# A change to a kernel

A Trainium2 kernel in Tile for eight cores. Each change is traced through the code before it is run; then its result is given, and at the end why.

## The inputs

From the reference program:

~~~python
D_MODEL = 1024
BATCH = 1
SEQ = 1024
DEPTH = 2
GRID_W = 64
CTX_LEN = 256
N_FOURIER_GROUPS = 4
FOURIER_GROUP_DIM = D_MODEL // 8
FOURIER_WIDTH = N_FOURIER_GROUPS * FOURIER_GROUP_DIM
N_SGU_HEADS = 4
SGU_HEAD_DIM = D_MODEL // 8
SGU_WIDTH = N_SGU_HEADS * SGU_HEAD_DIM
CHUNK = 128
EVEN_IN_WIDTH = FOURIER_WIDTH + 2 * SGU_WIDTH
EVEN_OUT_WIDTH = FOURIER_WIDTH + SGU_WIDTH
NA_HEADS = 16
NA_HEAD_DIM = D_MODEL // NA_HEADS
WIN_H = 8
WIN_W = 16
D_FF = 2816
CONV_W = 3
N_MOD = 6
EPS = 1e-6
NEG_INF = -1e30
N_EVEN = (DEPTH + 1) // 2
N_ODD = DEPTH // 2
kernel_name = "hybrid_fourier_sgu_natten_dit"
_drawn_inputs = setup_float32
def setup_float32(seed: int = 0) -> dict:
    key = jax.random.key(0)
    ks = jax.random.split(key, 24)
    nrm = jax.random.normal
    D = D_MODEL
    return {
        "x": nrm(ks[0], (BATCH, SEQ, D), jnp.float32),
        "c": nrm(ks[1], (BATCH, D), jnp.float32),
        "ctx": nrm(ks[2], (BATCH, CTX_LEN, D), jnp.float32),
        "c_ctx": nrm(ks[3], (D,), jnp.float32),
        "norm1_g": 1.0 + 0.1 * nrm(ks[4], (DEPTH, D), jnp.float32),
        "norm2_g": 1.0 + 0.1 * nrm(ks[5], (DEPTH, D), jnp.float32),
        "ada_w": 0.5 * D ** -0.5 * nrm(ks[6], (DEPTH, D, N_MOD * D), jnp.float32),
        "ada_b": 0.02 * nrm(ks[7], (DEPTH, N_MOD * D), jnp.float32),
        "even_w_in": D ** -0.5 * nrm(ks[8], (N_EVEN, D, EVEN_IN_WIDTH), jnp.float32),
        "even_w_s": CHUNK ** -0.5 * nrm(ks[9], (N_EVEN, N_SGU_HEADS, CHUNK, CHUNK), jnp.float32),
        "even_b_s": 1.0 + 0.1 * nrm(ks[10], (N_EVEN, N_SGU_HEADS, CHUNK), jnp.float32),
        "even_w_out": EVEN_OUT_WIDTH ** -0.5 * nrm(ks[11], (N_EVEN, EVEN_OUT_WIDTH, D), jnp.float32),
        "odd_w_qkv": D ** -0.5 * nrm(ks[12], (N_ODD, D, 3 * D), jnp.float32),
        "odd_q_g": 1.0 + 0.1 * nrm(ks[13], (N_ODD, NA_HEAD_DIM), jnp.float32),
        "odd_k_g": 1.0 + 0.1 * nrm(ks[14], (N_ODD, NA_HEAD_DIM), jnp.float32),
        "odd_rpb": 0.1 * nrm(ks[15], (N_ODD, NA_HEADS, 2 * WIN_H - 1, 2 * WIN_W - 1), jnp.float32),
        "odd_w_o": D ** -0.5 * nrm(ks[16], (N_ODD, D, D), jnp.float32),
        "ffn_w_up": D ** -0.5 * nrm(ks[17], (DEPTH, D, 2 * D_FF), jnp.float32),
        "ffn_conv_w": CONV_W ** -0.5 * nrm(ks[18], (DEPTH, CONV_W, D_FF), jnp.float32),
        "ffn_conv_b": 0.02 * nrm(ks[19], (DEPTH, D_FF), jnp.float32),
        "ffn_w_down": D_FF ** -0.5 * nrm(ks[20], (DEPTH, D_FF, D), jnp.float32),
    }
def setup_float32(seed=0):
    import zlib
    import numpy as np
    out = dict(_drawn_inputs(seed))
    spreads = {}
    factors = {'ctx': 2.769,
     'even_b_s': 3.456,
     'odd_q_g': 8.0,
     'odd_k_g': 8.0,
     'odd_rpb': 29.066,
     'ffn_conv_b': 8.0}
    for name, (base, spread) in spreads.items():
        noise = np.random.default_rng([zlib.crc32(name.encode()), seed]).standard_normal(out[name].shape)
        drawn = base * np.exp(spread * noise) if base else spread * noise
        out[name] = __import__('jax').numpy.asarray(drawn.astype(out[name].dtype))
    for name, factor in factors.items():
        out[name] = (out[name] * factor).astype(out[name].dtype)
    return out
def setup_inputs():
    return {k: jnp.asarray(v).astype(jnp.bfloat16) for k, v in setup_float32(0).items()}
~~~

## The kernel

This version passes the check below. Parts that the changes do not touch are left out, as marked.

~~~python
import math
from contextlib import ExitStack
import ml_dtypes
import numpy as np
import concourse.bass as bass
from concourse import mybir
from concourse.kernels.custom_comms.operand import DstId, remote_transfer
from concourse.libnrt import (
    PhysicalAddress,
    get_dma_mask_from_physical,
    logical_to_physical_core_id,
)
BF = mybir.dt.bfloat16
F32 = mybir.dt.float32
AF = mybir.ActivationFunctionType
ALU = mybir.AluOpType
AX = mybir.AxisListType
ALL = ("core_a", "core_b", "hbm")
PAIR = ("core_a", "core_b")
G8 = [list(range(8))]
EPS = 1e-6
NEG = -1e30
def input_shard_spec():
    return {
        "even_w_s": (None, PAIR, None, None),
        "even_b_s": (None, PAIR, None),
        "odd_rpb": (None, ALL, None, None),
        "ffn_conv_w": (None, None, "hbm"),
        "ffn_conv_b": (None, "hbm"),
        "ffn_w_down": (None, "hbm", None),
    }
OFFB = [0, 8, 24, 32]
ROW0 = [0, 4]
def host_tables():
# ... lines 35 to 46 left out
    ang = 2 * np.pi * (np.outer(l, l) % 256) / 256
    t["dftc"] = np.stack([np.cos(ang) / 16.0, -np.sin(ang) / 16.0], 1).reshape(2, 128, 512).astype(bf).copy()
    blk = np.zeros((128, 128), np.float32)
    blk[:64, :64] = 1
# ... lines 51 to 53 left out
    for B in range(4):
# ... lines 55 to 59 left out
    for r in range(8):
# ... lines 61 to 68 left out
        if r < 7:
            mk[r, :, 12 + r + 1] = 1
    t["masks"] = mk
    nm = np.full((8, 128, 12, 32), NEG, np.float32)
    for R in range(2):
        for B in range(4):
            for ri in range(8):
                for ci in range(16):
# ... lines 77 to 82 left out
                    nm[R * 4 + B, ci * 8 + ri][ok] = 0
    t["nmask"] = nm.reshape(8, 128, 384).transpose(1, 0, 2).astype(bf).copy()
    return t
def phys_of(arm, r):
    return logical_to_physical_core_id(arm.logical - arm.logical % 8 + r, arm.node_id_4 & 1, trn_type="TRN2")
def kernel(tc, ins, outs):
    nc = tc.nc
    T = {k: nc.inline_tensor(v, name="tbl_" + k) for k, v in host_tables().items()}
    with (
        tc.sbuf_pool(name="sb", bufs=1) as sb,
        tc.sbuf_pool(name="wk", bufs=2) as wk,
        tc.psum_pool(name="ps", bufs=1) as pp,
        tc.tile_pool(name="dr", bufs=1, space=bass.MemoryType.DRAM) as dr,
    ):
        with tc.manual_schedule(engines={mybir.EngineType.Activation}):
            body(tc, nc, ins, outs, T, sb, wk, pp, dr)
def body(tc, nc, ins, outs, T, sb, wk, pp, dr):
    def big(name):
        return pp.tile([128, 1024], F32, name=name, tag="big", bufs=3)
    def sm(name, dt=F32):
        return pp.tile([128, 512 if dt == F32 else 1024], dt, name=name, tag="sm", bufs=2)
    cur = [None]
    def tl(shape, dt, name, **kw):
        return cur[0].tile(shape, dt, name=name, **kw)
    def tp(shape, dt, name, **kw):
        return sb.tile(shape, dt, name=name, **kw)
    def after(inst, gate, sync=True):
        if gate is not None:
            c = mybir.DependencyClass.Sync if sync else mybir.DependencyClass.NoSync
            tc.add_manual_dep(inst.ins, gate.ins.name, mybir.DependencyInfo(c, mybir.DependencyReason.DATA), reason="order of loads")
        return inst
    mm = nc.tensor.matmul
    pid = nc.sync.partition_id()
# ... lines 116 to 123 left out
    s1a = ExitStack()
    cur[0] = s1a.enter_context(tc.sbuf_pool(name="s1a", bufs=1))
    rFl = tl([128, 8, 130], BF, "rFl")
    rFc = tl([128, 8, 34], BF, "rFc")
# ... lines 128 to 142 left out
    def load_ada(i, gate=None):
        src = ins["ada_w"][i].rearrange("(k p) n -> p k n", p=128)
        ts = tp([128, 8, 256], BF, f"adas{i}", tag="adas")
        tr = tp([128, 8, 512], BF, f"adar{i}", tag="adar")
        def do_s():
            after(nc.sync.dma_start(out=ts[:], in_=src[:, :, bass.ds(pid * 256, 256)]), gate)
        def do_r():
            for h in range(2):
                after(nc.sync.dma_start(out=tr[:, 4 * h:4 * h + 4, :], in_=src[:, 4 * h:4 * h + 4, bass.ds(pid * 512 + 2048, 512)]), gate)
        return (ts, tr), do_s, do_r
    adaw = [None, None]
    adaw[0], do_s, do_r = load_ada(0)
# ... lines 155 to 159 left out
    zp = tl([30, 128], BF, "zp")
    nc.gpsimd.memset(zp[:], 0.0)
    nc.sync.dma_start(out=zp[:, 48:79], in_=ins["odd_rpb"][0].rearrange("h d c -> (h d) c"))
    win = tl([128, 8, 3, 128], BF, "win")
# ... lines 164 to 173 left out
    z2 = tl([128, 736], BF, "z2")
    nc.gpsimd.memset(z2[:], 0.0)
    scr1 = dr.tile([30, 128], BF, name="scr1")
    nc.sync.dma_start(out=scr1[:], in_=zp[:])
    scr2 = dr.tile([128, 736], BF, name="scr2")
    nc.sync.dma_start(out=scr2[:], in_=z2[:])
    s2 = scr2[:]
# ... lines 181 to 185 left out
    bsb = tl([128, 128], BF, "bsb")
    nc.sync.dma_start(out=bsb[:], in_=ins["even_b_s"][0][0:1, :].to_broadcast([128, 128]))
    masks = tp([128, 24], F32, "masks")
    nc.sync.dma_start(out=masks[:], in_=T["masks"][bass.ds(pid, 1), :, :].rearrange("a p n -> (a p) n"))
    def load_sq(name, src, ks, t=None, gate=None):
        if t is None:
            t = tp([128, 8, 1024], BF, name, tag="wsq")
        s = src.rearrange("(k p) n -> p k n", p=128)
        for k in ks:
            after(nc.sync.dma_start(out=t[:, k:k + 2, :], in_=s[:, k:k + 2, :]), gate)
        return t
    wout = load_sq("wout", ins["even_w_out"][0], (4, 6))
    xo = tl([128, 1024], BF, "xo")
# ... lines 199 to 207 left out
        for B in range(4):
# ... lines 209 to 218 left out
    def wup_tile(i, j0):
        pool, tag, bufs = (sb, "wupa", 2) if j0 < 4 else (wupb[0], "wupb", 4)
        return pool.tile([128, 8, 2, 256], BF, name=f"wup{i}_{j0}", tag=tag, bufs=bufs)
    def load_up(i, j0, gate=None):
        s = ins["ffn_w_up"][i].rearrange("(k p) n -> p k n", p=128)
        n = min(2, 11 - j0) * 128
        t = wup_tile(i, j0)
        for gv in range(2):
            after(nc.sync.dma_start(out=t[:, :, gv, 0:n], in_=s[:, :, bass.ds(par * 1408 + gv * 2816 + j0 * 128, n)]), gate)
        return t
    def load_dn(i, gate=None):
        dn = tp([128, 11, 1024], BF, f"wdn{i}", tag="wdn")
        s = ins["ffn_w_down"][i].rearrange("(j p) n -> p j n", p=128)
        for j0, j1 in ((0, 3), (3, 6), (6, 9), (9, 11)):
            after(nc.sync.dma_start(out=dn[:, j0:j1, :], in_=s[:, j0:j1, :]), gate)
        return dn
    ones = tp([128, 128], BF, "ones")
    nc.gpsimd.memset(ones[:], 1.0)
    epst = tp([128, 1], F32, "epst")
    nc.gpsimd.memset(epst[:], EPS)
    vec0 = tp([128, 144], F32, "vec0")
    vec1 = tp([128, 72], F32, "vec1")
# ... lines 241 to 252 left out
    def pair_send(sem, dst, src):
        for arm in tc.SwitchCoreId([mybir.EngineType.Pool], n=128):
            me = arm.logical % 8
            ps, pd = phys_of(arm, me), phys_of(arm, me ^ 1)
            pa = PhysicalAddress.from_phys(pd)
            cc.remote_dma_fused([
                remote_transfer(
                    dst_ids=[DstId(rid=pa.rid, pnc=pa.pnc)],
                    dma_engine_mask=get_dma_mask_from_physical(ps, pd),
                    remote_sem=sem.sem, src=src, dst=dst,
                )
            ])
    def exch(dst, src):
        sem = sems.pop()
        pair_send(sem, dst, src)
        cc.wait_inc(sem, 16, acquire=[dst])
    def bcast(dst, src):
        sem = sems.pop()
        inc = cc.remote_dma_broadcast_einops(dst, src, remote_sem=sem, repeat="R p f -> S p R f")
        return cc.wait_inc(sem, inc, acquire=[dst])
    def a2a(dst, src):
        sem = sems.pop()
        inc = cc.remote_dma_broadcast_einops(dst[:], src[:], remote_sem=sem, rearrange="R p S f -> S p R f")
        return cc.wait_inc(sem, inc, acquire=[dst[:]])
    mods = [tp([128, 2, 48], F32, f"mod{i}") for i in range(2)]
    As = [[tp([128, 2, 8], F32, f"A{i}_{n}") for n in range(2)] for i in range(2)]
    def ada_mm(i, part, mloc, o):
        nm, base = (2, 0) if part == 0 else (4, 2)
        p = sm(f"pada{i}{part}")
        for m in range(nm):
            for k in range(8):
                mm(p[:, 2 * m:2 * m + 2], lhsT=adaw[i][part][:, k, m * 128:(m + 1) * 128], rhs=svec[:, k, :], start=(k == 0), stop=(k == 7))
        nc.vector.tensor_copy(mloc[:, o:o + nm, :], p[:, 0:2 * nm].rearrange("p (m v) -> p m v", v=2))
    def ada_put(i, part, e):
        nm, base = (2, 0) if part == 0 else (4, 16)
        b = vec0[:, 48 + 48 * i + base:48 + 48 * i + base + 8 * nm].rearrange("p (r m) -> p r m", r=8)
        for v in range(2):
            o = mods[i][:, v, base:base + 8 * nm].rearrange("p (r m) -> p r m", r=8)
            nc.vector.tensor_tensor(o, e.rearrange("p r (m v) -> p r m v", v=2)[:, :, :, v], b, op=ALU.add)
    def ada_A(i, n):
        a = As[i][n]
        sc = mods[i][:, :, 8 + 24 * n:16 + 24 * n]
        g = vec0[:, 16 + 16 * n + 8 * i:24 + 16 * n + 8 * i]
        nc.vector.tensor_scalar(a[:], sc, 1.0, None, op0=ALU.add)
        return nc.vector.tensor_tensor(a[:], a[:], g.unsqueeze(1).to_broadcast([128, 2, 8]), op=ALU.mult)
    def sh(i, n, v):
        return mods[i][:, v, 24 * n:24 * n + 8]
    def gate(i, n, v):
        return mods[i][:, v, 16 + 24 * n:24 + 24 * n]
    mls = tl([128, 2, 2], F32, "mls")
    ada_mm(0, 0, mls, 0)
# ... lines 304 to 309 left out
    def rows_norm(i):
        nc.scalar.activation(rst[:, i:i + 1], ss[:, i:i + 1], AF.Ln, bias=epst[:], scale=1.0 / 1024)
        nc.scalar.activation(rst[:, i:i + 1], rst[:, i:i + 1], AF.Exp, scale=-0.5)
        nc.vector.tensor_scalar(xn[:, i, :], xhf[:, i, :], rst[:, i:i + 1], None, op0=ALU.mult)
    for i in range(5):
        junk = wk.tile([128, 1024], BF, name="junk", tag="qrr")
# ... lines 316 to 320 left out
    for k in range(8):
# ... lines 322 to 324 left out
        for a, b, v, on_act in ((0, 512, 0, k % 2), (512, 640, 1, 1 - k % 2)):
            if on_act:
                nc.scalar.activation(hT[:, k, a:b], p[:, a:b], AF.Identity, scale=A0[0][:, v, k:k + 1], bias=sh(0, 0, v)[:, k:k + 1])
            else:
                nc.vector.tensor_scalar(hT[:, k, a:b], p[:, a:b], A0[0][:, v, k:k + 1], sh(0, 0, v)[:, k:k + 1], op0=ALU.mult, op1=ALU.add)
    pf = big("pf")
    for k in range(8):
        for a, b in ((0, 512), (512, 640)):
            mm(pf[:, a:b], lhsT=win[:, k, 0, :], rhs=hT[:, k, a:b], start=(k == 0), stop=(k == 7))
    fT = tl([128, 640], BF, "fT", tag="fT")
    nc.vector.tensor_copy(fT[:], pf[:, 0:640])
    pv = big("pv")
    for i in range(5):
        for k in range(8):
            mm(pv[:, i * 128:(i + 1) * 128], lhsT=hT[:, k, i * 128:(i + 1) * 128], rhs=win[:, k, 2, :], start=(k == 0), stop=(k == 7))
    pu = big("pu")
    for a, b in ((0, 512), (512, 640)):
        for k in range(8):
# ... lines 343 to 350 left out
    vss = tl([128, 5], F32, "vss")
    nc.vector.tensor_reduce(vss[:], vsq[:], axis=AX.X, op=ALU.add)
    nc.scalar.activation(vss[:], vss[:], AF.Ln, bias=epst[:], scale=1.0 / 128)
    vr = tl([128, 5], F32, "vr")
    nc.scalar.activation(vr[:], vss[:], AF.Exp, scale=-0.5)
    vc = tl([128, 5, 128], BF, "vc")
    nc.vector.tensor_tensor(vc[:], vg[:], vr[:].unsqueeze(2).to_broadcast([128, 5, 128]), op=ALU.mult)
    fcs = tl([128, 5, 256], BF, "fcs")
    for i0 in (0, 2, 4):
# ... lines 360 to 367 left out
    nc.vector.tensor_copy(wsT[:], p[:, 0:128])
    pF = big("pF")
    for q in range(2):
        for i in range(4):
# ... lines 372 to 375 left out
    for i in range(4):
        mm(pFc[:, 256:257], lhsT=fcs[:, i, 0:128], rhs=alt[:], start=(i == 0), stop=(i == 3))
    pS = big("pS")
    for i in range(5):
        mm(pS[:, i * 128:(i + 1) * 128], lhsT=vc[:, i, :], rhs=wsT[:], start=True, stop=True)
# ... lines 381 to 384 left out
    for t in (Gl, Gc, Fl, Fc):
        nc.gpsimd.memset(t[:], 0.0)
    S_ = tl([128, 512], F32, "S_")
    nc.scalar.copy(S_[:], pF[:, 512:1024])
    nc.vector.tensor_tensor(Fl[:, 0:4, 1:129], pF[:, 0:512].rearrange("p (s w) -> p s w", w=128), S_[:].rearrange("p (s w) -> p s w", w=128), op=ALU.add)
    def rev(t, start, dims):
        a = t[:, 0:512]
        return bass.AP(a.tensor, a.offset + start, [list(a.ap[0])] + dims)
    nc.vector.tensor_tensor(Fl[:, 4, 2:129], rev(pF, 511, [[-1, 127]]), rev(S_, 511, [[-1, 127]]), op=ALU.subtract)
    nc.vector.tensor_tensor(Fl[:, 5:8, 1:129], rev(pF, 384, [[-128, 3], [-1, 128]]), rev(S_, 384, [[-128, 3], [-1, 128]]), op=ALU.subtract)
    nc.scalar.copy(Fl[:, 4, 1:2], pFc[:, 256:257])
    nc.scalar.copy(Fc[:, :, 1:33], pFc[:, 0:256].rearrange("p (s w) -> p s w", w=32))
    for t, w in ((Fl, 128), (Fc, 32)):
        nc.gpsimd.tensor_copy(t[:, 1:8, 0:1], t[:, 0:7, w:w + 1])
        nc.gpsimd.tensor_copy(t[:, 0:7, w + 1:w + 2], t[:, 1:8, 1:2])
    a2a(rFl, Fl)
    a2a(rFc, Fc)
    sg = tl([128, 5, 128], F32, "sg", tag="vsq")
    nc.vector.tensor_tensor(sg[:], pS[:, 0:640].rearrange("p (a b) -> p a b", b=128), bsb[:].unsqueeze(1).to_broadcast([128, 5, 128]), op=ALU.add)
    gg = tl([128, 640], BF, "gg", tag="fT")
    nc.vector.tensor_tensor(gg[:], sg[:].rearrange("p a b -> p (a b)"), uT[:], op=ALU.mult)
    for t, w, base in ((Gl, 128, 0), (Gc, 32, 512)):
        n = 4 * w
        for hf in range(2):
            src = gg[:, base:base + n]
            m = masks[:, hf:hf + 1]
            s4 = src.rearrange("p (s w) -> p s w", w=w)
            nc.vector.tensor_scalar(t[:, 4 * hf:4 * hf + 4, 1:w + 1], s4, m, None, op0=ALU.mult)
            if hf == 0:
                nc.vector.tensor_scalar(t[:, 1:5, 0:1], s4[:, :, w - 1:w], m, None, op0=ALU.mult)
                nc.vector.tensor_scalar(t[:, 0:3, w + 1:w + 2], s4[:, 1:4, 0:1], m, None, op0=ALU.mult)
            else:
                nc.vector.tensor_scalar(t[:, 5:8, 0:1], s4[:, 0:3, w - 1:w], m, None, op0=ALU.mult)
                nc.vector.tensor_scalar(t[:, 3:7, w + 1:w + 2], s4[:, :, 0:1], m, None, op0=ALU.mult)
# ... lines 419 to 433 left out
    for k in range(8):
        nc.tensor.transpose(p[:, k * 128:(k + 1) * 128], xo[:, k * 128:(k + 1) * 128], ident[:])
    nc.scalar.copy(xT[:, :, 1:129], p[:].rearrange("p (k n) -> p k n", n=128))
    p = sm("pxc", BF)
    for k in range(8):
        nc.tensor.transpose(p[:, k * 34:(k + 1) * 34], xc[:, k * 128:(k + 1) * 128], ident[0:34, 0:34])
        nc.tensor.transpose(p[:, 512 + k * 2:512 + (k + 1) * 2], xh[:, k * 128:(k + 1) * 128], ident[0:2, 0:2])
    nc.scalar.copy(xT[:, :, 130:164], p[:, 0:272].rearrange("p (k n) -> p k n", n=34))
    hv = p[:, 512:528].rearrange("p (k n) -> p k n", n=2)
    nc.scalar.copy(xT[:, :, 0:1], hv[:, :, 0:1])
    nc.scalar.copy(xT[:, :, 129:130], hv[:, :, 1:2])
    aT = tl([128, 8, 164], BF, "aT")
    for o, (rl, rc) in ((4, (rGl, rGc)), (0, (rFl, rFc))):
        vl = rl[:].rearrange("p (g e) f -> p g e f", e=2)
        vcx = rc[:].rearrange("p (g e) f -> p g e f", e=2)
        nc.vector.tensor_tensor(aT[:, o:o + 4, 0:130], vl[:, :, 0, :], vl[:, :, 1, :], op=ALU.add)
        aT_done = nc.vector.tensor_tensor(aT[:, o:o + 4, 130:164], vcx[:, :, 0, :], vcx[:, :, 1, :], op=ALU.add)
    def fm_stats(sq, W, nm, outs_, col=False):
        p = sm("pst" + nm)
        for k in range(8):
            mm(p[:, 0:W], lhsT=ones[:], rhs=sq[:, k, :], start=(k == 0), stop=(k == 7))
        if col:
            for k in range(8):
                mm(p[:, W:W + 1], lhsT=sq[:, k, 0:128], rhs=ones[:, 0:1], start=(k == 0), stop=(k == 7))
            W += 1
        lv = wk.tile([128, 164], F32, name="lv", tag="lv", bufs=1)
        nc.scalar.activation(lv[:, 0:W], p[:, 0:W], AF.Ln, bias=epst[:], scale=1.0 / 1024)
        for dst, a, b in outs_:
            nc.scalar.activation(dst, lv[:, a:b], AF.Exp, scale=-0.5)
    def halo_fix(dst, nsh, k0, k1, cols):
        for c, mc, v in cols:
            nc.vector.scalar_tensor_tensor(dst[:, k0:k1, c], dst[:, k0:k1, c], masks[:, mc:mc + 1], nsh[:, v, mc - 2, k0:k1], op0=ALU.mult, op1=ALU.add)
    def make_nsh(i, nm):
        nsh = tp([128, 2, 2, 8], F32, nm)
        for v in range(2):
            for e in range(2):
                nc.gpsimd.tensor_scalar(nsh[:, v, e, :], sh(i, 1, v), masks[:, 20 + e:21 + e], -1.0, op0=ALU.mult, op1=ALU.mult)
        return nsh
    def proj_res(i, w, a, W, segs, x, h, hp, rv, nsh, cols, nm):
        nv = len(segs)
        sq = tl([128, 8, W], BF, "sq" + nm, tag="sq")
        for v in range(nv):
            nc.gpsimd.tensor_copy(h[:, :, W + v], sh(i, 1, v))
        for m0 in range(0, 8, 2):
            p = big("py" + nm)
            for m in (m0, m0 + 1):
                c = (m - m0) * 512
                for k in (4, 5, 6, 7, 0, 1, 2, 3):
                    mm(p[:, c:c + W], lhsT=w[:, k, m * 128:(m + 1) * 128], rhs=a[:, k, :], start=(k == 4), stop=(k == 3))
            for m in (m0, m0 + 1):
                c = (m - m0) * 512
                for s0, s1, v, _ in segs:
                    nc.vector.scalar_tensor_tensor(x[:, m, s0:s1], p[:, c + s0:c + s1], gate(i, 0, v)[:, m:m + 1], x[:, m, s0:s1], op0=ALU.mult, op1=ALU.add)
                    nc.scalar.activation(h[:, m, s0:s1], x[:, m, s0:s1], AF.Identity, scale=As[i][1][:, v, m:m + 1])
                nc.gpsimd.tensor_tensor(sq[:, m, :], x[:, m, :], x[:, m, :], op=ALU.mult)
            if m0 in (2, 6):
                halo_fix(h, nsh, m0 - 2, m0 + 2, cols)
                f = lambda t: t[:, m0 - 2:m0 + 2, :].rearrange("p a b -> p (a b)")
                exch(f(hp), f(h))
        fm_stats(sq, W, nm, [(rv[:, 0, :], 0, W)])
        for c, mc, v in cols:
            nc.vector.tensor_scalar(rv[:, 0, c:c + 1], rv[:, 0, c:c + 1], masks[:, mc:mc + 1], masks[:, mc + 18:mc + 19], op0=ALU.mult, op1=ALU.add)
        exch(rv[:, 1, :], rv[:, 0, :])
    seg0 = [(0, 130, 0, 0), (130, 164, 1, 130)]
# ... lines 498 to 509 left out
    wb = ExitStack()
    wupb[0] = wb.enter_context(tc.sbuf_pool(name="wupb", bufs=1, reuse_waits="tile"))
    s2a = wb.enter_context(tc.sbuf_pool(name="s2a", bufs=1, reuse_waits="tile"))
    hall = [s2a.tile([128, 8, 2, 160], BF, name=f"hall{i}", tag=f"hall{i}") for i in range(4)]
    rvall = s2a.tile([128, 8, 161], F32, name="rvall")
    xbr = s2a.tile([128, 8, 16], F32, name="xbr")
    rO = s2a.tile([128, 8, 130], BF, name="rO")
    hpar1 = s2a.tile([128, 8, 131], BF, name="hpar1")
    rv1 = s2a.tile([128, 2, 130], F32, name="rv1")
    rs1 = s2a.tile([128, 1024], BF, name="rs1")
    PC = [(0, 512), (512, 768), (768, 1024)]
    obuf = [dr.tile([8, 128, b - a], BF, name=f"obuf{a}") for a, b in PC]
    shared = [e0[1], rs0] + hall + [rvall, xbr, rO, hpar1, rv1, rs1] + obuf
    cur[0] = s1b.enter_context(tc.sbuf_pool(name="s1b", bufs=1, reuse_waits="tile"))
    def ffn_up(i, W, segs, hown, hpar, rv, wup, act, hook):
        nv = len(segs)
        WW = W + nv
        P = {}
        w3 = tp([128, 11], F32, f"w3_{i}")
        nc.vector.tensor_tensor(w3[:], vec2[:, 33 * i:33 * i + 11], vec2[:, 33 * i + 11:33 * i + 22], op=ALU.add)
        nc.vector.tensor_tensor(w3[:], w3[:], vec2[:, 33 * i + 22:33 * i + 33], op=ALU.add)
        def part(j, b):
            h = (hown, hpar)[b]
            p = P[j]
            for gv in range(2):
                o = gv * 512 + b * WW
                for k in range(8):
                    last = mm(p[:, o:o + WW], lhsT=wup[j // 2][:, k, gv, (j % 2) * 128:(j % 2) * 128 + 128], rhs=h[:, k, :], start=(k == 0), stop=(k == 7))
            return last
        pend = []
        def evac(j):
# ... lines 541 to 545 left out
            bb = wk.tile([128, 4], F32, name="bb", bufs=3)
            nc.vector.tensor_scalar(bb[:, 0:nv], p[:, W:WW], w3[:, j:j + 1], cb, op0=ALU.mult, op1=ALU.add)
            nc.vector.tensor_copy(bb[:, 2:2 + nv], p[:, 512 + W:512 + WW])
            T_ = wk.tile([128, 2, W], F32, name="Tt", tag="wA", bufs=3)
            nc.vector.tensor_tensor(T_[:], gp[:, :, 0:W], rv[:], op=ALU.mult)
            t = wk.tile([128, 2, W - 2], F32, name="ct", tag="qrr")
            nc.scalar.mul(t[:], T_[:, :, 0:W - 2], w_[0])
            U = wk.tile([128, 2, W - 2], BF, name="Ut", tag="wC")
            nc.vector.tensor_tensor(U[:], vp[:, :, 1:W - 1], rv[:, :, 1:W - 1], op=ALU.mult)
            nc.vector.scalar_tensor_tensor(t[:], T_[:, :, 1:W - 1], w_[1], t[:], op0=ALU.mult, op1=ALU.add)
            nc.vector.scalar_tensor_tensor(t[:], T_[:, :, 2:W], w_[2], t[:], op0=ALU.mult, op1=ALU.add)
            if pend:
                fin(*pend.pop())
            pend.append((j, t, U, bb))
        def fin(j, t, U, bb):
            s = wk.tile([128, 2, W - 2], BF, name="st", tag="wD")
            for a, b, v in segs:
                nc.scalar.activation(s[:, :, a:b], t[:, :, a:b], AF.Silu, bias=bb[:, v:v + 1])
                nc.vector.scalar_tensor_tensor(act[:, j, :, a:b], U[:, :, a:b], bb[:, 2 + v:3 + v], s[:, :, a:b], op0=ALU.add, op1=ALU.mult)
        def second(j):
            last = part(j, 1)
            hook(j, last)
            evac(j)
        for j in range(11):
            P[j] = big(f"pup{i}")
            part(j, 0)
            if j == 2:
# ... lines 573 to 581 left out
    def build_bias(gate_):
        after(nc.sync.dma_start(out=nmask[:], in_=T["nmask"][:, :, :]), gate_)
        for h in range(2):
            for R in range(2):
                for B in range(4):
                    base = s2.offset + (h * 4 + B) * 16 * 736 + (11 - 4 * R) * 32
                    src = bass.AP(s2.tensor, base, [[736, 16], [-32, 8], [1, 384]])
                    after(nc.sync.dma_start(out=bias[:, h, R * 4 + B, :], in_=src), gate_)
    def add_mask(h):
        for t in range(0, 8, 4):
            nc.vector.tensor_tensor(bias[:, h, t:t + 4, :], bias[:, h, t:t + 4, :], nmask[:, t:t + 4, :], op=ALU.add)
    wqkv = tp([128, 8, 3, 128], BF, "wqkv")
    blk = tp([128, 128], BF, "blk")
# ... lines 595 to 626 left out
    for v in range(2):
        nc.gpsimd.tensor_copy(sh1[:, :, v], sh(1, 0, v))
        nc.gpsimd.tensor_copy(shb[:, :, v, :], sh(1, 0, v).unsqueeze(2).to_broadcast([128, 8, 128]))
    pb = sm("pb")
    for i in range(2):
# ... lines 632 to 637 left out
    nc.vector.tensor_copy(bqk[:], pb[:, 0:4])
    bvt = tp([128, 2, 128], F32, "bvt")
    nc.vector.tensor_copy(bvt[:], pb[:, 128:384].rearrange("p (v d) -> p v d", v=2))
    nc.scalar.preload_act_table_set("natural_log_exp_and_others")
    ps0 = tl([128, 8, 162], BF, "ps0")
    seg1 = [(0, 130, 0, 0), (130, 162, 1, 130)]
    x2 = tp([128, 8, 162], F32, "x2", tag="adar")
    hqt = tp([128, 8, 160], BF, "hq", tag="hpar0")
    hq = [hqt[:, 2 * i:2 * i + 2, :] for i in range(4)]
    sq = tl([128, 8, 162], BF, "sqb", tag="sq")
    A1 = As[1]
    def dn_send(m0):
        f = lambda t: t[:, m0:m0 + 2, :].rearrange("p a b -> p (a b)")
        exch(f(rs0), f(ps0))
    def dn_recv(m0):
        for m in (m0, m0 + 1):
            for s0, s1, v, _ in seg1:
                nc.vector.scalar_tensor_tensor(x2[:, m, s0:s1], rs0[:, m, s0:s1], gate(0, 1, v)[:, m:m + 1], x1[:, m, s0 + 1:s1 + 1], op0=ALU.mult, op1=ALU.add)
            for a, b, v, oa in ((0, 128, 0, 0), (130, 162, 1, 128)):
                nc.scalar.activation(hq[m // 2][:, m % 2, oa:oa + b - a], x2[:, m, a:b], AF.Identity, scale=A1[0][:, v, m:m + 1])
            nc.gpsimd.tensor_tensor(sq[:, m, :], x2[:, m, :], x2[:, m, :], op=ALU.mult)
        i = m0 // 2
        bcast(hall[i][:].rearrange("p r a b -> p r (a b)"), hq[i].rearrange("p a b -> p (a b)"))
    for m0 in range(0, 8, 2):
        p = big("pdn0")
        for m in (m0, m0 + 1):
            c = (m - m0) * 512
            for j in range(11):
                mm(p[:, c:c + 324], lhsT=wdn0[:, j, m * 128:(m + 1) * 128], rhs=act0[:, j].rearrange("p b w -> p (b w)"), start=(j == 0), stop=(j == 10))
        for m in (m0, m0 + 1):
            c = (m - m0) * 512
            nc.scalar.copy(ps0[:, m, :], p[:, c + 162:c + 324])
            for s0, s1, v, _ in seg1:
                nc.vector.scalar_tensor_tensor(x1[:, m, s0 + 1:s1 + 1], p[:, c + s0:c + s1], gate(0, 1, v)[:, m:m + 1], x1[:, m, s0 + 1:s1 + 1], op0=ALU.mult, op1=ALU.add)
        dn_send(m0)
        if m0:
            dn_recv(m0 - 2)
    dn_recv(6)
    rvq = tp([128, 161], F32, "rvq")
    ordered = ExitStack()
    ordered.enter_context(tc.manual_schedule(engines={mybir.EngineType.PE, mybir.EngineType.DVE}))
    pk, pkc, pq = big("pk"), sm("pkc"), big("pq")
    def qk_mm(k):
        hh = hall[k // 2][:, :, k % 2, :]
        st, sp = (k == 0), (k == 7)
        for a in range(2):
            mm(pk[:, a * 512:(a + 1) * 512], lhsT=wqkv[:, k, 1, :], rhs=hh[:, 4 * a:4 * a + 4, 0:128], start=st, stop=sp)
        mm(pkc[:, 0:256], lhsT=wqkv[:, k, 1, :], rhs=hh[:, :, 128:160], start=st, stop=sp)
        for a in range(2):
            mm(pq[:, a * 512:(a + 1) * 512], lhsT=wqkv[:, k, 0, :], rhs=hh[:, 4 * a:4 * a + 4, 0:128], start=st, stop=sp)
    for k in range(4):
        qk_mm(k)
    fm_stats(sq, 162, "b", [(rvq[:, 0:128], 0, 128), (rvq[:, 128:161], 130, 163)], col=True)
    bcast(rvall[:], rvq[:])
    xb = tp([128, 8, 2], F32, "xb")
    nc.vector.tensor_copy(xb[:, :, 0:1], x2[:, :, 0:1])
    nc.vector.tensor_copy(xb[:, :, 1:2], x2[:, :, 127:128])
    bcast(xbr[:], xb[:].rearrange("p k e -> p (k e)"))
    for k in range(4, 8):
        qk_mm(k)
    s1b.close()
    s2_ = ExitStack()
    cur[0] = s2_.enter_context(tc.sbuf_pool(name="s2", bufs=1, reuse_waits="tile"))
    qk = tl([128, 2304], BF, "qk", tag="qk")
    qh = qk[:, 0:1024].rearrange("p (a b c r) -> p a b c r", a=2, b=4, c=16)
    kh = qk[:, 1024:2304]
    hctx = tl([128, 4, 2, 256], BF, "hctx", tag="hctx")
    for i in range(4):
        nc.gpsimd.tensor_copy(hctx[:, i].rearrange("p a (r c) -> p a r c", r=8), hall[i][:, :, :, 128:160].rearrange("p r a c -> p a r c"))
    vctx = tl([128, 2, 128], BF, "vctx")
    pvv = big("pvv")
    def v_mm(*Rs):
        for R in Rs:
            for k in range(8):
                mm(pvv[:, R * 128:(R + 1) * 128], lhsT=hall[k // 2][:, R, k % 2, 0:128], rhs=wqkv[:, k, 2, :], start=(k == 0), stop=(k == 7))
    Vw = [tl([128, 4, 128], BF, f"Vw{B}") for B in range(4)]
    def v_win(B):
        p = sm("pvw")
        for e in range(2):
            mm(p[:, 0:512], lhsT=sel[:, B, e, :], rhs=vsb[:].rearrange("p (i e) d -> p e i d", e=2)[:, e], start=(e == 0), stop=(e == 1))
        nc.scalar.copy(Vw[B][:].rearrange("p i d -> p (i d)"), p[:, 0:512])
    gq, gk = vec1[:, 70:71], vec1[:, 71:72]
    gqk = tl([128, 1], F32, "gqk")
    nc.vector.scalar_tensor_tensor(gqk[:], gq, 0.125, gk, op0=ALU.mult, op1=ALU.mult)
    rl = lambda a: rvall[:, 4 * a:4 * a + 4, 0:128]
    segs = [(pkc, 0, 256, bqk[:, 3:4], 1024, rvall[:, :, 128:160]), (pk, 0, 512, bqk[:, 2:3], 0, rl(0)), (pk, 512, 512, bqk[:, 2:3], 512, rl(1)),
            (pq, 0, 512, bqk[:, 0:1], None, rl(0)), (pq, 512, 512, bqk[:, 0:1], None, rl(1))]
    Q = {}
    def sA(i):
        ps, a, n, b_, o, rvv = segs[i]
        kr = wk.tile([128, 512], F32, name="kr", tag="wA", bufs=3)
        r_ = rvv.shape[1]
        nc.vector.tensor_tensor(kr[:, 0:n].rearrange("p (r c) -> p r c", r=r_), ps[:, a:a + n].rearrange("p (r c) -> p r c", r=r_), rvv, op=ALU.mult)
        sq_ = wk.tile([128, 512], BF, name="qsq", tag="wC")
        nc.scalar.activation(sq_[:, 0:n], kr[:, 0:n], AF.Square, bias=b_)
        Q[i] = [kr, sq_, None]
    def sB(i):
        n = segs[i][2]
        p = sm("pqs")
        mm(p[:, 0:n], lhsT=blk[:], rhs=Q[i][1][:, 0:n], start=True, stop=True)
        rr = wk.tile([128, 512], F32, name="qrr")
        nc.scalar.activation(rr[:, 0:n], p[:, 0:n], AF.Ln, bias=epst[:], scale=1.0 / 64)
        nc.scalar.activation(rr[:, 0:n], rr[:, 0:n], AF.Exp, scale=-0.5)
        Q[i][2] = rr
    def sC(i):
        ps, a, n, b_, o, _ = segs[i]
        kr, _, rr = Q[i]
        if o is not None:
            nc.vector.scalar_tensor_tensor(kh[:, o:o + n], kr[:, 0:n], b_, rr[:, 0:n], op0=ALU.add, op1=ALU.mult)
        else:
            R = a // 512
            eng = nc.gpsimd if R else nc.vector
            eng.tensor_scalar(kr[:], kr[:], b_, gqk[:], op0=ALU.add, op1=ALU.mult)
            v4 = lambda x: x.rearrange("p (r b c) -> p r b c", b=4, c=16)
            for B in range(4):
                eng.tensor_tensor(qh[:, R, B].rearrange("p c r -> p r c"), v4(kr[:])[:, :, B, :], v4(rr[:])[:, :, B, :], op=ALU.mult)
    onef = tl([1, 1], F32, "onef")
    nc.gpsimd.memset(onef[:], 1.0)
    rvc = tl([1, 256], F32, "rvc", tag="oT")
    nc.gpsimd.tensor_copy(rvc[:].rearrange("p (r c) -> p r c", r=8), rvall[0:1, :, 128:160])
    rcol = tl([128, 2], F32, "rcol")
    v_mm(0, 1)
    sA(0)
    sA(1)
    v_mm(2)
    sB(0)
    sA(2)
    v_mm(3)
    prc = sm("prc")
    for a in range(2):
        mm(prc[:, a:1 + a], lhsT=rvc[0:1, a * 128:(a + 1) * 128], rhs=onef[:], start=True, stop=True)
    sB(1)
    sC(0)
    sA(3)
    v_mm(4)
    sB(2)
    sC(1)
    v_mm(5)
    sA(4)
    sC(2)
    sB(3)
    v_mm(6, 7)
    vsb = tl([128, 8, 128], BF, "vsb", tag="oT")
    for R in range(8):
        nc.vector.scalar_tensor_tensor(vsb[:, R, :], pvv[:, R * 128:(R + 1) * 128], rvall[:, R, 160:161], bvt[:, 0, :], op0=ALU.mult, op1=ALU.add)
    sC(3)
    sB(4)
    pvc = sm("pvc")
    for a in range(2):
        for k in range(8):
            mm(pvc[:, a * 128:(a + 1) * 128], lhsT=hctx[:, k // 2, k % 2, a * 128:(a + 1) * 128], rhs=wqkv[:, k, 2, :], start=(k == 0), stop=(k == 7))
    nc.vector.tensor_copy(rcol[:], prc[:, 0:2])
    for e in range(2):
        nc.vector.scalar_tensor_tensor(vctx[:, e, :], pvc[:, e * 128:(e + 1) * 128], rcol[:, e:e + 1], bvt[:, 1, :], op0=ALU.mult, op1=ALU.add)
    sC(4)
    k4 = kh[:, 0:1024].rearrange("p (r c) -> p r c", c=64)
    units = [(R, B, h) for R in range(2) for B in range(4) for h in range(2)]
    NU = len(units)
    SP, PE_, PT, DEN, NM, OS = {}, {}, {}, {}, {}, {}
    first = []
    sbuf2 = [big("psc0"), big("psc1")]
    pvo = big("pvo")
    pob = pvo[:, 512:576].bitcast(BF)
    def a_scores(u):
        if u >= NU:
            return
        R, B, h = units[u]
        h0, h1 = 64 * h, 64 * h + 64
        q_ = qh[h0:h1, R, B].rearrange("p c r -> p (c r)")
        p = SP[u] = sbuf2[u % 2]
        mm(p[:, 128:512], lhsT=ident[:], rhs=bias[:, h, R * 4 + B, :], start=True, stop=False)
        mm(p[:, 128:512], lhsT=q_, rhs=k4[h0:h1, ROW0[R]:ROW0[R] + 12, OFFB[B]:OFFB[B] + 32], start=False, stop=True)
        mm(p[:, 512:768], lhsT=q_, rhs=kh[h0:h1, 1024:1280], start=True, stop=True)
    def a_max(u):
        if u >= NU:
            return
        NM[u] = wk.tile([128, 1], F32, name="nm", bufs=3)
        nc.vector.tensor_reduce(NM[u][:], SP[u][:, 128:768], axis=AX.X, op=ALU.max, negate=True)
    def a_exp(u):
        if u >= NU:
            return
        if u % 2 == 0:
            DEN[u // 2] = wk.tile([128, 2], F32, name="den", bufs=3)
        PE_[u] = wk.tile([128, 640], BF, name="pe_", tag="wD")
        nc.scalar.activation(PE_[u][:], SP[u][:, 128:768], AF.Exp, bias=NM[u][:], accum_out=DEN[u // 2][:, u % 2:u % 2 + 1])
    def a_trans(u):
        if u >= NU:
            return
        pt = sm("pt", BF)
        for t in range(5):
            nc.tensor.transpose(pt[:, t * 128:(t + 1) * 128], PE_[u][:, t * 128:(t + 1) * 128], ident[:])
        PT[u] = wk.tile([128, 5, 128], BF, name="pT", bufs=3)
        nc.vector.tensor_copy(PT[u][:, 0:2, :].rearrange("p a b -> p (a b)"), pt[:, 0:256])
        PT[u, 1] = pt
    def a_copy(u):
        if u < NU:
            nc.scalar.copy(PT[u][:, 2:5, :].rearrange("p a b -> p (a b)"), PT[u, 1][:, 256:640])
    def a_pv(j):
        R, B, _ = units[2 * j]
        for h in range(2):
            h0, h1 = 64 * h, 64 * h + 64
            for t in range(5):
                rhs = Vw[B][:, R + t, h0:h1] if t < 3 else vctx[:, t - 3, h0:h1]
                i_ = mm(pvo[:, h0:h1], lhsT=PT[2 * j + h][:, t, :], rhs=rhs, start=(t == 0), stop=(t == 4))
        first.append(i_)
    def a_osb(j):
        nc.vector.reciprocal(DEN[j][:], DEN[j][:])
        OS[j] = wk.tile([128, 128], BF, name="osb")
        nc.vector.tensor_tensor(OS[j][:].rearrange("p (h d) -> p h d", h=2), pvo[:, 0:128].rearrange("p (h d) -> p h d", h=2), DEN[j][:].unsqueeze(2).to_broadcast([128, 2, 64]), op=ALU.mult)
    def a_po(j):
        nc.tensor.transpose(pob[:, 0:128], OS[j][:], ident[:])
        return pob
    def a_oT(j, po):
        R, B, _ = units[2 * j]
        nc.vector.tensor_copy(
            oT[:, 4 * R:4 * R + 4, 1:129].rearrange("p s (e b c) -> p s e b c", e=2, b=4)[:, :, :, B, :],
            po[:, 0:128].rearrange("p (c s e) -> p s e c", s=4, e=2),
        )
    a_scores(0)
    a_max(0)
    a_scores(1)
    a_max(1)
    a_exp(0)
    for B in range(4):
        v_win(B)
    oT = tl([128, 8, 130], BF, "oT", tag="oT")
    nc.gpsimd.memset(oT[:], 0.0)
    for i in range(NU + 1):
        a_scores(i + 2)
        if i < NU:
            a_exp(i + 1)
        a_max(i + 2)
        if i < NU:
            a_trans(i)
            a_copy(i)
        if i % 2 == 1 and i > 2:
            j = (i - 3) // 2
            po = a_po(j)
            a_oT(j, po)
        if i % 2 == 0 and i >= 2:
            a_pv(i // 2 - 1)
            a_osb(i // 2 - 1)
    po = a_po(NU // 2 - 1)
    a_oT(NU // 2 - 1, po)
    ordered.close()
    S = {"first": first[0]}
    g_ = S["first"]
    wo = load_sq("wo", ins["odd_w_o"][0], (4, 6, 0, 2), gate=g_)
    for j0 in (4, 6, 8):
        wup1.append(load_up(1, j0, g_))
    nc.vector.tensor_copy(oT[:, 1:8, 0:1], oT[:, 0:7, 128:129])
    nc.vector.tensor_copy(oT[:, 0:7, 129:130], oT[:, 1:8, 1:2])
    a2a(rO, oT)
    x3 = tp([128, 8, 130], F32, "x3", tag="adas")
    nc.gpsimd.tensor_copy(x3[:, :, 1:129], x2[:, :, 0:128])
    xv = xbr[:].rearrange("p r (k e) -> p k r e", e=2)
    for e, col, m0 in ((1, 0, 4), (0, 129, 12)):
        t = wk.tile([128, 8, 8], F32, name="hx")
        nc.gpsimd.tensor_tensor(t[:], xv[:, :, :, e], masks[:, m0:m0 + 8].unsqueeze(1).to_broadcast([128, 8, 8]), op=ALU.mult)
        nc.vector.tensor_reduce(x3[:, :, col], t[:], axis=AX.X, op=ALU.add)
    seg3 = [(0, 130, 0, 0)]
    hown1 = tp([128, 8, 131], BF, "hown1", tag="hown")
    proj_res(1, wo, rO, 130, seg3, x3, hown1, hpar1, rv1, make_nsh(1, "nsh1"), [(0, 2, 0), (129, 3, 0)], "c")
    nc.scalar.preload_act_table_set("silu_and_others")
    act1 = tp([128, 11, 2, 128], BF, "act1", tag="xT")
    def hook1(j, last):
        if j == 0:
            wup1.append(load_up(1, 10, last))
            st0["wdn1"] = load_dn(1, last)
    ffn_up(1, 130, [(0, 128, 0)], hown1, hpar1, rv1, wup1, act1, hook1)
    gx = tp([128, 2, 1024], F32, "gx", tag="adar")
    g2b, xr = gx[:, 0], gx[:, 1]
    for k0 in (0, 4):
        p = sm("pg2")
        for k in range(k0, k0 + 4):
            dg = wk.tile([128, 128], BF, name="dg")
            nc.gpsimd.tensor_scalar(dg[:], ident[:], gate(1, 1, 0)[:, k:k + 1], None, op0=ALU.mult)
            mm(p[:, (k - k0) * 128:(k - k0 + 1) * 128], lhsT=ones[:], rhs=dg[:], start=True, stop=True)
        nc.scalar.copy(g2b[:, k0 * 128:(k0 + 4) * 128], p[:, 0:512])
    xhi = s2a.tile([128, 8, 128], BF, name="xhi", tag="hall0")
    xlo = s2a.tile([128, 8, 128], BF, name="xlo", tag="hall1")
    nc.gpsimd.tensor_copy(xhi[:], x3[:, :, 1:129])
    nc.gpsimd.tensor_tensor(xlo[:], x3[:, :, 1:129], xhi[:], op=ALU.subtract)
    for k0 in (0, 4):
        p = sm("pxr")
        for k in range(k0, k0 + 4):
            c = (k - k0) * 128
            mm(p[:, c:c + 128], lhsT=xhi[:, k, :], rhs=ident[:], start=True, stop=False)
            mm(p[:, c:c + 128], lhsT=xlo[:, k, :], rhs=ident[:], start=False, stop=True)
        nc.scalar.copy(xr[:, k0 * 128:(k0 + 4) * 128], p[:, 0:512])
    ps1 = s2a.tile([128, 1024], BF, name="ps1", tag="hall2")
    z1 = tl([128, 1024], F32, "z1", tag="qk")
    orow = s2a.tile([128, 1024], BF, name="orow", tag="hall3")
    for i, (a, b) in enumerate(PC):
        p = big("pdn1")
        n = b - a
        for e in (1, 0):
            for j in range(11):
                mm(p[:, e * 512:e * 512 + n], lhsT=act1[:, j, e, :], rhs=st0["wdn1"][:, j, a:b], start=(j == 0), stop=(j == 10))
            if e == 1:
                nc.vector.tensor_tensor(ps1[:, a:b], p[:, 512:512 + n], g2b[:, a:b], op=ALU.mult)
                exch(rs1[:, a:b], ps1[:, a:b])
            else:
                nc.vector.tensor_tensor(z1[:, a:b], p[:, 0:n], g2b[:, a:b], op=ALU.mult)
                nc.vector.tensor_tensor(z1[:, a:b], z1[:, a:b], xr[:, a:b], op=ALU.add)
        nc.vector.tensor_tensor(orow[:, a:b], z1[:, a:b], rs1[:, a:b], op=ALU.add)
        sem = sems.pop()
        inc = cc.remote_dma_broadcast_einops(obuf[i][:].rearrange("r p f -> (r p) f"), orow[:, a:b], remote_sem=sem, repeat="R p f -> S (R p) f")
# ... lines 946 to 951 left out
~~~

## The check

Each version is built for the chip and then run in the instruction-level simulator with its race detector on. The run must end, and the outputs must be finite and agree with the reference within bounds. A version can fail by a data race, a semaphore race, a deadlock, NaN or inf, wrong values, a read of memory that it has not written, or a refusal by the build. The simulator fills memory that was never written with NaN and refuses most reads of bytes that still belong to an earlier tile. Tile gives a tile its slot at its first write; tiles of one tag take their slots in the order in which the code first writes them, while other ready work may be reordered; a deadlock over slots is found when the kernel is built.

## Change 1, to the kernel above

~~~diff
--- before.py
+++ after.py
@@ -778,26 +778,20 @@
     sB(3)
     v_mm(6, 7)
     vsb = tl([128, 8, 128], BF, "vsb", tag="oT")
-    for R in range(8):
-        nc.vector.scalar_tensor_tensor(vsb[:, R, :], pvv[:, R * 128:(R + 1) * 128], rvall[:, R, 160:161], bvt[:, 0, :], op0=ALU.mult, op1=ALU.add)
-    sC(3)
-    sB(4)
     pvc = sm("pvc")
     for a in range(2):
         for k in range(8):
             mm(pvc[:, a * 128:(a + 1) * 128], lhsT=hctx[:, k // 2, k % 2, a * 128:(a + 1) * 128], rhs=wqkv[:, k, 2, :], start=(k == 0), stop=(k == 7))
-    nc.vector.tensor_copy(rcol[:], prc[:, 0:2])
-    for e in range(2):
-        nc.vector.scalar_tensor_tensor(vctx[:, e, :], pvc[:, e * 128:(e + 1) * 128], rcol[:, e:e + 1], bvt[:, 1, :], op0=ALU.mult, op1=ALU.add)
-    sC(4)
+    sC(3)
+    def v_row(*Rs):
+        for R in Rs:
+            nc.vector.scalar_tensor_tensor(vsb[:, R, :], pvv[:, R * 128:(R + 1) * 128], rvall[:, R, 160:161], bvt[:, 0, :], op0=ALU.mult, op1=ALU.add)
     k4 = kh[:, 0:1024].rearrange("p (r c) -> p r c", c=64)
     units = [(R, B, h) for R in range(2) for B in range(4) for h in range(2)]
     NU = len(units)
     SP, PE_, PT, DEN, NM, OS = {}, {}, {}, {}, {}, {}
     first = []
     sbuf2 = [big("psc0"), big("psc1")]
-    pvo = big("pvo")
-    pob = pvo[:, 512:576].bitcast(BF)
     def a_scores(u):
         if u >= NU:
             return
@@ -826,19 +820,19 @@
         pt = sm("pt", BF)
         for t in range(5):
             nc.tensor.transpose(pt[:, t * 128:(t + 1) * 128], PE_[u][:, t * 128:(t + 1) * 128], ident[:])
-        PT[u] = wk.tile([128, 5, 128], BF, name="pT", bufs=3)
-        nc.vector.tensor_copy(PT[u][:, 0:2, :].rearrange("p a b -> p (a b)"), pt[:, 0:256])
+        PT[u] = [wk.tile([128, 2, 128], BF, name="pTa", bufs=3), wk.tile([128, 3, 128], BF, name="pTb", bufs=3)]
+        nc.vector.tensor_copy(PT[u][0][:].rearrange("p a b -> p (a b)"), pt[:, 0:256])
         PT[u, 1] = pt
     def a_copy(u):
         if u < NU:
-            nc.scalar.copy(PT[u][:, 2:5, :].rearrange("p a b -> p (a b)"), PT[u, 1][:, 256:640])
+            nc.scalar.copy(PT[u][1][:].rearrange("p a b -> p (a b)"), PT[u, 1][:, 256:640])
     def a_pv(j):
         R, B, _ = units[2 * j]
         for h in range(2):
             h0, h1 = 64 * h, 64 * h + 64
             for t in range(5):
                 rhs = Vw[B][:, R + t, h0:h1] if t < 3 else vctx[:, t - 3, h0:h1]
-                i_ = mm(pvo[:, h0:h1], lhsT=PT[2 * j + h][:, t, :], rhs=rhs, start=(t == 0), stop=(t == 4))
+                i_ = mm(pvo[:, h0:h1], lhsT=PT[2 * j + h][t // 2 > 0][:, t % 2 if t < 2 else t - 2, :], rhs=rhs, start=(t == 0), stop=(t == 4))
         first.append(i_)
     def a_osb(j):
         nc.vector.reciprocal(DEN[j][:], DEN[j][:])
@@ -854,15 +848,37 @@
             po[:, 0:128].rearrange("p (c s e) -> p s e c", s=4, e=2),
         )
     a_scores(0)
+    v_row(0, 1, 2, 3)
     a_max(0)
+    a_exp(0)
+    sB(4)
+    v_row(4, 5, 6, 7)
+    v_win(0)
     a_scores(1)
     a_max(1)
-    a_exp(0)
-    for B in range(4):
-        v_win(B)
+    v_win(1)
+    nc.vector.tensor_copy(rcol[:], prc[:, 0:2])
+    for e in range(2):
+        nc.vector.scalar_tensor_tensor(vctx[:, e, :], pvc[:, e * 128:(e + 1) * 128], rcol[:, e:e + 1], bvt[:, 1, :], op0=ALU.mult, op1=ALU.add)
+    v_win(2)
+    v_win(3)
+    sC(4)
+    pvo = big("pvo")
+    pob = pvo[:, 512:576].bitcast(BF)
     oT = tl([128, 8, 130], BF, "oT", tag="oT")
     nc.gpsimd.memset(oT[:], 0.0)
+    def residual_halo():
+        x3 = tp([128, 8, 130], F32, "x3", tag="adas")
+        nc.gpsimd.tensor_copy(x3[:, :, 1:129], x2[:, :, 0:128])
+        xv = xbr[:].rearrange("p r (k e) -> p k r e", e=2)
+        for e, col, m0 in ((1, 0, 4), (0, 129, 12)):
+            t = wk.tile([128, 8, 8], F32, name="hx")
+            nc.gpsimd.tensor_tensor(t[:], xv[:, :, :, e], masks[:, m0:m0 + 8].unsqueeze(1).to_broadcast([128, 8, 8]), op=ALU.mult)
+            nc.vector.tensor_reduce(x3[:, :, col], t[:], axis=AX.X, op=ALU.add)
+        return x3
     for i in range(NU + 1):
+        if i == 9:
+            x3 = residual_halo()
         a_scores(i + 2)
         if i < NU:
             a_exp(i + 1)
@@ -888,13 +904,6 @@
     nc.vector.tensor_copy(oT[:, 1:8, 0:1], oT[:, 0:7, 128:129])
     nc.vector.tensor_copy(oT[:, 0:7, 129:130], oT[:, 1:8, 1:2])
     a2a(rO, oT)
-    x3 = tp([128, 8, 130], F32, "x3", tag="adas")
-    nc.gpsimd.tensor_copy(x3[:, :, 1:129], x2[:, :, 0:128])
-    xv = xbr[:].rearrange("p r (k e) -> p k r e", e=2)
-    for e, col, m0 in ((1, 0, 4), (0, 129, 12)):
-        t = wk.tile([128, 8, 8], F32, name="hx")
-        nc.gpsimd.tensor_tensor(t[:], xv[:, :, :, e], masks[:, m0:m0 + 8].unsqueeze(1).to_broadcast([128, 8, 8]), op=ALU.mult)
-        nc.vector.tensor_reduce(x3[:, :, col], t[:], axis=AX.X, op=ALU.add)
     seg3 = [(0, 130, 0, 0)]
     hown1 = tp([128, 8, 131], BF, "hown1", tag="hown")
     proj_res(1, wo, rO, 130, seg3, x3, hown1, hpar1, rv1, make_nsh(1, "nsh1"), [(0, 2, 0), (129, 3, 0)], "c")
~~~

### Trace

1. The hunks, in the diff's order.
 - First hunk: the eight `vsb` rows move into `v_row`. `sB(4)`, the `rcol` copy, the two `vctx` writes and `sC(4)` leave this place. The `pvc` matmuls (tag `sm`) now precede `sC(3)`. `pvo` (tag `big`) is created later.
 - Second hunk: `pT` [128,5,128] becomes `pTa` [128,2,128] and `pTb` [128,3,128], with indices in `a_trans`, `a_copy` and `a_pv`.
 - Third hunk: a new order of `a_scores`, `v_row`, `a_max`, `a_exp`, `sB(4)`, `v_win`, `rcol`/`vctx` and `sC(4)`, then `pvo`, and `residual_halo` at `i == 9`.
 - Fourth hunk: the old `x3` block after `a2a(rO, oT)` goes.

2. Order in force. `ordered.enter_context(tc.manual_schedule(engines={mybir.EngineType.PE, mybir.EngineType.DVE}))` is open until `ordered.close()`, and `kernel` already puts Activation under a manual schedule. So PE, DVE and ACT each take this region in the order in which the code writes it. Only Pool and the queues stay free.

3. Tag `big`, three slots. Before this region `pk`, `pq` and `pvv` hold them. `psc0` is first written in `a_scores(0)`. The last reader of `pk` is `sA(2)` and of `pq` is `sA(4)`, both issued before `v_mm(6, 7)`, so `psc0` and `psc1` can take those two slots while `pvv` still lives. `pvo` is first written by `a_pv(0)` at `i = 2`, after `v_row(4, 5, 6, 7)` has read the last of `pvv`. DVE reaches that row after `a_max(0)`, which needs only `a_scores(0)`. Taken alone, this tag closes.

4. Operands of the early scores. Unit 0 is R=0, B=0, and reads `qh[h0:h1, 0, 0]`, which `sC(3)` writes (segment 3 has a=0, so R=0), and `kh`, written by `sC(0)` to `sC(2)`. All precede `a_scores(0)`. `sC(4)` fills R=1, first read by unit 8, whose scores are issued at `i = 6`; `sC(4)` is issued before the loop. The data are written first.

5. Tag `sm`, two slots: `return pp.tile([128, 512 if dt == F32 else 1024], dt, name=name, tag="sm", bufs=2)`. Each tile is 2 KiB per partition, one bank. There is no spare: three `big` tiles of 4 KiB make 12 KiB, two `sm` make 4 KiB, together the 16 KiB of a PSUM partition. The question is which tiles live together now. Call the slots X and Y.
 - `sB(0)`: `pqs` takes X and is freed by its `Ln`.
 - `prc` takes the other one, say Y. Its only reader is `nc.vector.tensor_copy(rcol[:], prc[:, 0:2])`.
 - `sB(1)`, `sB(2)`, `sB(3)`: each `pqs` takes X in turn and is freed by ACT's `Ln`.
 - In the old order `sB(4)` took X next, then `pvc` took X, and the copy of `prc` followed straight away on DVE.
 - In the new order `pvc` comes before `sB(4)`, so `pvc` takes X. Its only readers are the two `vctx` instructions.

6. Next first write in the tag: `sB(4)`, `mm(p[:, 0:n], lhsT=blk[:], rhs=Q[i][1][:, 0:n], ...)`. At that point X holds `pvc` and Y holds `prc`. Can either be released before `sB(4)` runs? The releases are these, all on DVE:
 `nc.vector.tensor_copy(rcol[:], prc[:, 0:2])` frees Y, and the two `vctx` lines free X.
 The DVE order from `sC(3)` on is: `v_row(0..3)`, `a_max(0)`, `v_row(4..7)`, `a_max(1)`, `rcol` copy, `vctx` 0, `vctx` 1. So the copy stands behind `a_max(1)`.

7. What `a_max(1)` needs. It reduces `SP[1][:, 128:768]`, written by the three matmuls of `a_scores(1)`. The PE order after `pvc` is: `a_scores(0)`, `sB(4)`, `v_win(0)`, `a_scores(1)`, `v_win(1)`. Thus `a_scores(1)` stands behind `sB(4)`, and also behind `v_win(0)`, which wants an `sm` slot itself.
 The circle: `sB(4)` matmul waits for a slot of `sm`; the slot waits for the `rcol` copy; the copy follows `a_max(1)` on DVE; `a_max(1)` waits for `a_scores(1)`; that follows `sB(4)` on PE.

8. Could something break the circle? A reorder of DVE or PE is excluded by the manual schedule of step 2. Another slot does not exist by step 5. Could `pqs` of `sB(4)` be placed ahead of `pvc`? Tiles of one tag are first written in code order, and the `pvc` matmuls come first in the code and on PE. Could `prc` have been released sooner? Its last access is the `rcol` copy, and a release depends on all accessors. Neither slot opens, on any timing.

9. The new `pT` pair. For t = 0, 1 the index `t // 2 > 0` is False, so tile 0 with `t % 2` = 0, 1. For t = 2, 3, 4 it is True, tile 1 with `t - 2` = 0, 1, 2. `pt[:, 0:256]` fills two blocks and `pt[:, 256:640]` three. The bytes total the same 1280 per buffer, and the two tags have three buffers each, as before. Correct.

10. `v_win` reads all of `vsb` by `e` halves. `v_win(0)` is written after `v_row(4, 5, 6, 7)`, so all eight rows are present. `vctx` is first read in `a_pv(0)`, after its writes. The `oT` tag passes from `rvc` (read by the `prc` matmuls) to `vsb` and then, after `v_win(3)`, to `oT`: in order.

11. `residual_halo` at `i = 9` makes `x3` from `x2` and `xbr`, both produced before the attention, and returns it to the name that `proj_res` uses. The `hx` product is on Pool with SBUF operands only, which is legal. The last readers of the earlier `adas` tile lie in lines left out, and no judgement rests on them.

12. Weighing. Steps 3, 4, 9 and 10 close. The `sm` circle of steps 6 to 8 holds on every schedule, and slots are resolved when the kernel is built, before any run. The forecast is a deadlock over the two `sm` slots, with `sB(4)` waiting behind `prc` and `pvc`.

Verdict before the run: it deadlocks (chance of passing: 3 in 100).

### Result

The version deadlocked.

~~~text
concourse.bass_interp.DeadlockException: Deadlock detected!
Tile dg_4301 (needed by I-4302, InstTensorScalarPtr from kernel.py::923) is waiting for a slot of tag 'dg' (without tag= or offset=, a tile's tag is its name) of pool 'wk' (bufs=2); all of that tag's slots are held by dg_4295, dg_4298.
Tile oT_2839 (needed by I-2840, InstMemset from kernel.py::869) is waiting for a slot of tag 'oT' (without tag= or offset=, a tile's tag is its name) of pool 's2' (bufs=1); all of that tag's slots are held by vsb_2763.
Tile pqs_2800 (needed by I-2801, InstMatmult from kernel.py::737) is waiting for a slot of tag 'sm' of pool 'ps' (bufs=2); all of that tag's slots are held by prc_2702, pvc_2764.
If the tiles on a line above must be live at the same time, raise bufs= for their tag or give some of them another tag.
Core 0, ins I-2803, InstActivation from kernel.py::739 deadlocked waiting for instruction I-2801, InstMatmult from kernel.py::737 to complete in instruction I-2803
Core 0, ins I-2804, InstActivation from kernel.py::740 deadlocked waiting for instruction I-2803, InstActivation from kernel.py::739 to complete in instruction I-2804
Core 0, ins I-2810, InstMatmult from kernel.py::717 deadlocked waiting for instruction I-2801, InstMatmult from kernel.py::737 to start in instruction I-2810
Core 0, ins I-2811, InstMatmult from kernel.py::717 deadlocked waiting for instruction I-2810, InstMatmult from kernel.py::717 to start in instruction I-2811
Core 0, ins I-2811, InstMatmult from kernel.py::717 deadlocked waiting for instruction I-2801, InstMatmult from kernel.py::737 to start in instruction I-2811
Core 0, ins I-2812, InstTensorCopy from kernel.py::718 deadlocked waiting for instruction I-2811, InstMatmult from kernel.py::717 to complete in instruction I-2812
Core 0, ins I-2812, InstTensorCopy from kernel.py::718 deadlocked waiting for instruction I-2801, InstMatmult from kernel.py::737 to start in instruction I-2812
[cut]
~~~

## Trying a fix

Steps 5 to 8 found this fault: `pqs_2800` (I-2801, line 737) waits for tag `sm`, whose two slots `prc_2702` and `pvc_2764` hold. A repair must release `prc` on DVE ahead of `a_max(1)`. Moving only the `rcol` copy does that and keeps the early scores.

~~~diff
--- before.py
+++ after.py
@@ -784,4 +784,5 @@
             mm(pvc[:, a * 128:(a + 1) * 128], lhsT=hctx[:, k // 2, k % 2, a * 128:(a + 1) * 128], rhs=wqkv[:, k, 2, :], start=(k == 0), stop=(k == 7))
     sC(3)
+    nc.vector.tensor_copy(rcol[:], prc[:, 0:2])
     def v_row(*Rs):
         for R in Rs:
@@ -858,5 +859,4 @@
     a_max(1)
     v_win(1)
-    nc.vector.tensor_copy(rcol[:], prc[:, 0:2])
     for e in range(2):
         nc.vector.scalar_tensor_tensor(vctx[:, e, :], pvc[:, e * 128:(e + 1) * 128], rcol[:, e:e + 1], bvt[:, 1, :], op0=ALU.mult, op1=ALU.add)
~~~

The `prc` matmuls precede `v_mm(4)`, so the moved copy waits on nothing later and `sB(4)` gets that slot. Its `Ln` follows `a_exp(0)`, which needs only `a_max(0)`; then `v_win(0)` and `v_win(1)` reuse the slot while `pvc` waits for `vctx`. No space is added. The remaining risk is a second fault that the deadlock hid, chiefly the earlier `x3` in tag `adas`, whose former readers are partly left out. Chance of passing: 87 in 100.

The patched version passed the check.

The run confirms that freeing `prc` suffices, and its pass shows no second fault, the earlier `x3` included; the patched version was not run on a chip. The patch cures the fault for the check and gives up nothing but the late `rcol` copy. "A repair must release `prc` on DVE ahead of `a_max(1)`" is too strong: by the code, `a_scores(1)` ahead of `sB(4)` also breaks the circle. That order was not run.

## Why change 1 failed

Tile's rule decides: a slot is released only after its tile's last accessor, and the manual schedule holds PE and DVE to code order. Before the change `sB(4)` stood ahead of the `pvc` matmuls, and the readers of `prc` and `pvc` followed them at once, with no score or maximum between. The lines on `oT` and `dg` are likely consequences: `v_win` is stuck, and the `dg` matmuls first write a later tile of tag `sm`.

On a chip. The build stops while the instructions are being ordered, so no program exists and nothing reaches a chip.

The trace in hindsight. The forecast was right, and by the true cause. Steps 5 to 8 decided it, and they hold. The message prints the two holders and the waiting tile that they named.

Step 11 left the earlier `adas` readers open. The patched version keeps `residual_halo` at `i == 9` and passes, so that placement did no harm in the check.

To carry over. When a change moves the first writes or the readers of tiles that share a tag, under a fixed order of engines, list the tag's first writes in code order. At each first write that finds every slot held, check that the last accessor of at least one holder can run without that write, counting the waits through every engine. It is enough that one slot opens: in the patched version the readers of `pvc` still stand behind `sB(4)`, and the slot of `prc` serves.
